# A change to a kernel

A Trainium2 kernel in raw Bass. Each change is traced through the code before it is run; then its result is given, and at the end why.

## The inputs

From the reference program:

~~~python
D_MODEL = 1024
BATCH = 1
SEQ = 1024
DEPTH = 2
DEC_BATCH = 8
DEC_SEQ = 16
PAST_LEN = 1024
CHUNK = 64
N_MIXERS = 2
N_ATT_LAYERS = (DEPTH + 1) // 2
N_MLP_LAYERS = DEPTH // 2
N_HEADS = 8
QK_NOPE_DIM = 128
QK_ROPE_DIM = 64
V_HEAD_DIM = 128
Q_LORA_RANK = 384
KV_LORA_RANK = 256
ROPE_THETA = 10000.0
Q_BLOCK = 128
SGU_CHUNK = 128
SGU_WIDTH = D_MODEL
SGU_GROUPS = 8
SGU_GROUP_DIM = SGU_WIDTH // SGU_GROUPS
D_FF = 4 * D_MODEL
EPS = 1e-6
kernel_name = 'hybrid_mla_chunkmlp_streaming_step'
_drawn_inputs = setup_inputs
def setup_inputs(seed: int = 0) -> dict:
    key = jax.random.key(seed)
    ks = iter(jax.random.split(key, 48))
    def nrm(shape, scale):
        return jax.random.normal(next(ks), shape, jnp.float32) * scale
    def gain(shape):
        return 1.0 + nrm(shape, 0.05)
    NA, NB = N_ATT_LAYERS, N_MLP_LAYERS
    return {
        'x_prompt': nrm((BATCH, SEQ, D_MODEL), 1.0),
        'x_sample': nrm((DEC_BATCH, DEC_SEQ, D_MODEL), 1.0),
        'cache_ckv': nrm((NA, DEC_BATCH, PAST_LEN, KV_LORA_RANK), 1.0),
        'cache_kpe': nrm((NA, DEC_BATCH, PAST_LEN, QK_ROPE_DIM), 1.0),
        'c_prompt': nrm((BATCH, D_MODEL), 1.0),
        'c_sample': nrm((DEC_BATCH, D_MODEL), 1.0),
        'ada_w': nrm((DEPTH, D_MODEL, 6 * D_MODEL), 0.5 * D_MODEL ** -0.5),
        'ada_b': nrm((DEPTH, 6 * D_MODEL), 0.02),
        'norm1_g': gain((DEPTH, D_MODEL)),
        'norm2_g': gain((DEPTH, D_MODEL)),
        'ffn_w1': nrm((DEPTH, D_MODEL, D_FF), D_MODEL ** -0.5),
        'ffn_w2': nrm((DEPTH, D_FF, D_MODEL), D_FF ** -0.5),
        'mla_w_in': nrm((NA, D_MODEL, Q_LORA_RANK + KV_LORA_RANK + QK_ROPE_DIM), D_MODEL ** -0.5),
        'mla_g_qa': gain((NA, Q_LORA_RANK)),
        'mla_g_kva': gain((NA, KV_LORA_RANK)),
        'mla_w_q_up': nrm((NA, Q_LORA_RANK, N_HEADS * (QK_NOPE_DIM + QK_ROPE_DIM)), Q_LORA_RANK ** -0.5),
        'mla_w_uk': nrm((NA, KV_LORA_RANK, N_HEADS, QK_NOPE_DIM), KV_LORA_RANK ** -0.5),
        'mla_w_uv': nrm((NA, KV_LORA_RANK, N_HEADS, V_HEAD_DIM), KV_LORA_RANK ** -0.5),
        'mla_g_qn': gain((NA, QK_NOPE_DIM)),
        'mla_g_qr': gain((NA, QK_ROPE_DIM)),
        'mla_g_kn': gain((NA, QK_NOPE_DIM)),
        'mla_g_kr': gain((NA, QK_ROPE_DIM)),
        'mla_w_o': nrm((NA, N_HEADS * V_HEAD_DIM, D_MODEL), (N_HEADS * V_HEAD_DIM) ** -0.5),
        'cm_w_in': nrm((NB, D_MODEL, 2 * SGU_WIDTH), D_MODEL ** -0.5),
        'cm_g_v': gain((NB, SGU_WIDTH)),
        'cm_w_s': nrm((NB, SGU_GROUPS, SGU_CHUNK, SGU_CHUNK), SGU_CHUNK ** -0.5),
        'cm_b_s': gain((NB, SGU_GROUPS, SGU_CHUNK)),
        'cm_w_o': nrm((NB, SGU_WIDTH, D_MODEL), SGU_WIDTH ** -0.5),
    }
def setup_inputs(seed=0):
    import zlib
    import numpy as np
    out = dict(_drawn_inputs(seed))
    spreads = {}
    factors = {'cache_ckv': 3.66,
     'cache_kpe': 6.95,
     'mla_g_qa': 8.0,
     'mla_g_qn': 8.0,
     'mla_g_qr': 8.0,
     'mla_g_kn': 8.0,
     'cm_b_s': 5.901}
    for name, (base, spread) in spreads.items():
        noise = np.random.default_rng([zlib.crc32(name.encode()), seed]).standard_normal(out[name].shape)
        drawn = base * np.exp(spread * noise) if base else spread * noise
        out[name] = __import__('jax').numpy.asarray(drawn.astype(out[name].dtype))
    for name, factor in factors.items():
        out[name] = (out[name] * factor).astype(out[name].dtype)
    return out
~~~

## The kernel

This version passes the check below. Parts that the changes do not touch are left out, as marked.

~~~python
from contextlib import ExitStack
import numpy as np
import concourse.bass as bass
from concourse import mybir
F32 = mybir.dt.float32
F32R = mybir.dt.float32r
BF16 = mybir.dt.bfloat16
ALU = mybir.AluOpType
ACT = mybir.ActivationFunctionType
AX = mybir.AxisListType
P = 128
D = 1024
KT = D // P
SEQ = 1024
NB = 8
TS = 16
# ... lines 17 to 20 left out
DN, DR = 128, 64
QL, KL = 384, 256
A_W = QL + KL + DR
PAST = 1024
# ... lines 25 to 57 left out
class Steps:
# ... lines 59 to 65 left out
    def run(self, ins):
        self.then(ins)
        self.done()
# ... lines 69 to 72 left out
def f(ap):
    return ap.bitcast(F32)
# ... lines 75 to 107 left out
def latent_phase(nc, psum, io, ident, c_silu, far, cqT, ckvT, krT, ahead):
# ... lines 109 to 112 left out
    with Phase(nc, "lat") as ph:
        raw = ph.sb("raw", [P, RR, FRONT])
        w_hi = ph.sb("w_hi", [P, KT, A_W], F32R)
        w_lo = ph.sb("w_lo", [P, KT, A_W], F32R)
# ... lines 117 to 168 left out
        def w_raw(k, n):
# ... lines 170 to 172 left out
        with nc.Block() as block:
# ... lines 174 to 245 left out
            def _(act):
# ... lines 247 to 276 left out
                def latT_split(t):
                    cols = slice(tiles[t] * P, (tiles[t] + 1) * P)
# ... lines 279 to 314 left out
            def _(dve):
# ... lines 316 to 366 left out
                def latT_split(t):
                    cols = slice(tiles[t] * P, (tiles[t] + 1) * P)
# ... lines 369 to 475 left out
def prompt_attention_phase(nc, psum, io, ident, c_silu, cqT, ckvT, krT, ahead):
    PAIRS = H // 2
    QT = QL // P
    T = SEQ // P
    GR = T // 2
    N = 2 * 2 * GR
# ... lines 482 to 489 left out
    before = [sum(len(c) for c in chunks[:n]) for n in range(N + 1)]
# ... lines 491 to 494 left out
    with Phase(nc, "patt") as ph:
# ... lines 496 to 534 left out
        exp_ready = ph.sem("exp_ready")
# ... lines 536 to 540 left out
        o_ready = ph.sem("o_ready")
# ... lines 542 to 554 left out
        with nc.Block() as block:
# ... lines 556 to 831 left out
            def _(pe):
# ... lines 833 to 888 left out
                def values(p, g):
                    j, s = g // GR, g % 2
                    pe.wait_ge(pT_ready, p * C + (2 + before[2 * g + 2]))
                    pe.wait_ge(o_ready, p * GN + (g + 1))
# ... lines 893 to 932 left out
class Ahead:
# ... lines 934 to 970 left out
    def split_lo(self, dve, p, i):
        (hi, lo), raw = ((self.wq, self.q_raw), (self.wkv, self.kv_raw))[i]
        dve.wait_ge(self.w_hi_ready, p * 2 + (i + 1))
        dve.tensor_tensor(lo[:], raw[:], f(hi[:]), ALU.subtract).then_inc(self.w_ready, 1)
    def project(self, pe, p, t, cqT, ckvT, psum):
        QT, b, toks = QL // P, 2 * (t % 3), slice(t * P, (t + 1) * P)
        if t == 0:
            pe.wait_ge(self.w_ready, p * 2 + 1)
        for k in range(QT):
            mm3(pe, psum[:, b, 0:2 * (DN + DR)], cqT[0][:, k, toks], cqT[1][:, k, toks],
                self.wq[0][:, k, :], self.wq[1][:, k, :], k == 0, k == QT - 1)
        if t == 0:
            pe.wait_ge(self.w_ready, p * 2 + 2)
        for k in range(2):
            mm = mm3(pe, psum[:, b + 1, :], ckvT[0][:, k, toks], ckvT[1][:, k, toks],
                     self.wkv[0][:, k, :], self.wkv[1][:, k, :], k == 0, k == 1)
        mm.then_inc(self.proj_ready, 1)
    def load_query_weights(self, sp, io):
        for c in range(4):
            cols = slice(c * 2 * (DN + DR), (c + 1) * 2 * (DN + DR))
            sp.dma_start(self.wq_raw[:, :, cols], io["w_q"][:, :, cols]).then_inc(self.wq_in[c], 16)
# ... lines 992 to 999 left out
def sample_query_phase(nc, psum, io, ident, cqT, ckvT, krT, wuk, qe, qrT, s_new, ahead):
# ... lines 1001 to 1003 left out
    with Phase(nc, "sq") as ph:
# ... lines 1005 to 1021 left out
        w_hi, w_ready = ph.sem("w_hi"), ph.sem("w_ready")
        q_ready, sq_ready, ss_ready, r_ready = ph.sem("q_ready"), ph.sem("sq_ready"), ph.sem("ss_ready"), ph.sem("r_ready")
        qtok_ready, qT_raw, qT_ready = ph.sem("qtok_ready"), ph.sem("qT_raw"), ph.sem("qT_ready")
        qe_raw, qe_f_ready, qe_ready = ph.sem("qe_raw"), ph.sem("qe_f_ready"), ph.sem("qe_ready")
        k_ready, ksq_ready, kss_ready, kr_ready = ph.sem("k_ready"), ph.sem("ksq_ready"), ph.sem("kss_ready"), ph.sem("kr_ready")
# ... lines 1027 to 1033 left out
        with nc.Block() as block:
# ... lines 1035 to 1067 left out
            def _(act):
                def wq_split(c):
                    act.wait_ge(wq_in[c], 16)
                    act.activation(wq_hi[:, :, chunk(c)], wq_raw[:, :, chunk(c)], ACT.Copy).then_inc(w_hi, 1)
                def squares(c):
                    act.wait_ge(q_ready, c + 1)
                    act.activation(sq[:, c, :], psum[:, c, 0:2 * HW], ACT.Square).then_inc(sq_ready, 1)
# ... lines 1075 to 1079 left out
                for i in range(2):
                    act.wait_ge(wuk_in[i], 16)
                    act.activation(wuk[0][:, i, :], wuk_raw[:, i, :], ACT.Copy).then_inc(w_hi, 1)
                squares(2)
                squares(3)
                act.wait_ge(k_ready, 1)
# ... lines 1086 to 1102 left out
            def _(dve):
                step = Steps(dve, dve_step)
                def wq_split(c):
                    dve.wait_ge(w_hi, c + 1)
                    dve.tensor_tensor(wq_lo[:, :, chunk(c)], wq_raw[:, :, chunk(c)], f(wq_hi[:, :, chunk(c)]),
                                      ALU.subtract).then_inc(w_ready, 1)
                def sums(c):
                    dve.wait_ge(sq_ready, c + 1)
# ... lines 1111 to 1136 left out
                for i in range(2):
                    dve.wait_ge(w_hi, 4 + i + 1)
# ... lines 1139 to 1152 left out
                dve.tensor_copy(rn_wide[:], rs[:, 2, :].unsqueeze(2).to_broadcast([P, H, TS])).then_inc(wide_ready, 1)
# ... lines 1154 to 1158 left out
                dve.tensor_tensor(s_new[:], psum[:, 2, 0:P], s_nope[:], ALU.add).then_inc(done, 1)
            @block.tensor
            def _(pe):
# ... lines 1162 to 1172 left out
                mm.then_inc(k_ready, 1)
# ... lines 1174 to 1201 left out
def sample_attention_phase(nc, psum, io, ident, wuk, qe, qrT, s_new, a, ahead):
    T = PAST // P
# ... lines 1204 to 1208 left out
    with Phase(nc, "satt") as ph:
# ... lines 1210 to 1212 left out
        lT_hi, lT_lo = sb("lT_hi", 72, [P, 2, PAST], F32R), sb("lT_lo", 120, [P, 2, PAST], F32R)
        l_raw, l_new = sb("l_raw", 0, [P, T, KL]), sb("l_new", 24, [P, NB, KL])
        l_hi, l_lo = sb("l_hi", 8, [P, T, KL], F32R), sb("l_lo", 16, [P, T, KL], F32R)
        oT, wuv = sb("oT", 32, [P, 2, H, NB, TS]), sb("wuv", 40, [P, 2, H * DN])
# ... lines 1217 to 1219 left out
        st_nope = sb("st_nope", 67.5, [P, H, TS])
# ... lines 1221 to 1232 left out
        k_ready = ph.sem("k_ready")
        sq_ready = ph.sem("sq_ready")
# ... lines 1235 to 1240 left out
        exp_ready = ph.sem("exp_ready")
        inv_ready = ph.sem("inv_ready")
        l_hi_ready, l_ready = ph.sem("l_hi_ready"), ph.sem("l_ready")
# ... lines 1244 to 1246 left out
        o_ready, oT_raw = ph.sem("o_ready"), ph.sem("oT_raw")
# ... lines 1248 to 1258 left out
        with nc.Block() as block:
            @block.sync
            def _(sp):
                def load_l(b, q):
                    sp.dma_start(l_raw[:, 2 * q:2 * q + 2, :], io["cache"][b, :, 2 * q:2 * q + 2, :]
                                 ).then_inc(l_in[q], 16)
                def load_next(b, again):
                    for q in range(4):
                        sp.wait_ge(lT_ready, b * T + (2 * q + 2))
                        ahead.load_latents(sp, io, b + 1, q)
                        if again:
                            sp.wait_ge(l_ready, b * 4 + (q + 1 - 4))
                            load_l(b, q)
                        sp.wait_ge(k_ready, b * T + (8 + 2 * q + 2))
                        ahead.load_positions(sp, io, b + 1, q)
                for q in range(4):
                    load_l(0, q)
                sp.dma_start(wuv[:], io["w_uv"]).then_inc(const_in, 16)
# ... lines 1277 to 1285 stand in the diff
                        sp.wait_ge(a.wo_ready, k - n + 1)
                    sp.dma_start(a.w_raw[k % n][:], io["w_o0"][k]).then_inc(a.wo_in[k % n], 16)
                def load_m(t):
                    sp.dma_start(a.m[:, t % 2], mixT[:, :, tokens(t)]).then_inc(a.m_in[t % 2], 16)
                def load_x(t):
                    sp.dma_start(a.x[t][:], io["x"][t]).then_inc(a.x_in[t], 16)
# ... lines 1292 to 1297 stand in the diff
                for table, row in ((a.gate_t, GATE1), (a.scale_t, SCALE2), (a.shift_t, SHIFT2)):
                    load_table(sp, table, io["mod"], 0, row, 0, a.tab_in)
                for k in range(len(a.w_raw), KT):
                    load_wo(k)
                for t in (2, 3):
                    sp.wait_ge(a.m_ready, t - 1)
# ... lines 1304 to 1307 left out
            def _(pool):
                def rms(b, t, step):
                    c = t % 2
                    pool.wait_ge(ss_ready, b * T + (2 + t + 1))
                    step.run(pool.tensor_tensor(ms[:, c, :], ss[:, c, :], eps[:], ALU.add))
                    pool.wait_ge(st_ready, b * T + (t + 1))
                    pool.tensor_tensor(rn[:, c, :], ms[:, c, :], power[:], ALU.pow).then_inc(rn_ready, 1)
                def tail(b, q):
                    pool.wait_ge(l_hi_ready, b * 4 + (q + 1))
                    part = (slice(None), slice(2 * q, 2 * q + 2))
                    pool.tensor_tensor(l_lo[part], l_raw[part], f(l_hi[part]), ALU.subtract).then_inc(l_ready, 1)
                def body(b, prev, nxt):
# ... lines 1320 to 1332 left out
                pool.dma_start(l_new[0:TS, :, :], io["ckv_new"][SAMPLE].rearrange("(b t) l -> t b l", t=TS)
# ... lines 1334 to 1339 left out
                first_step.run(pool.tensor_scalar(a.ms[:, 0:1], a.ss[:, 0:1], 1.0 / D, EPS, ALU.mult, ALU.add))
                pool.tensor_tensor(a.rstd[:, 0:1], a.ms[:, 0:1], a.power, ALU.pow).then_inc(a.rstd_ready, 1)
            @block.scalar
            def _(act):
                def lT_split(b, t):
                    if t % 2 == 0:
                        act.wait_ge(lT_in[t // 2], b * 16 + 16)
                    act.wait_ge(k_ready, b * T + (t + 1))
                    keys = slice(t * P, (t + 1) * P)
                    act.activation(lT_hi[:, :, keys], lT_raw[:, :, keys], ACT.Copy).then_inc(lT_hi_ready, 1)
                def squares(b, t):
                    act.wait_ge(k_ready, b * T + (8 + t + 1))
# ... lines 1352 to 1354 left out
                    act.activation(sq[:, c, 0:2 * CW].rearrange("p (a n) -> p a n", a=2), psum[:, k:k + 2, 0:CW],
                                   ACT.Square).then_inc(sq_ready, 1)
                def evict_scores(b, half):
                    act.wait_ge(sb_raw, b * T + (2 + 4 * half + 4))
                    act.wait_ge(exp_ready, b + 1)
                    act.activation(s[:, half * 512:half * 512 + 512], psum[:, SB, :], ACT.Copy).then_inc(s_ready, 1)
                def before(b, slot):
                    if slot < 4:
                        part = (slice(None), slice(2 * slot, 2 * slot + 2))
                        act.wait_ge(l_in[slot], b * 16 + 16)
                        act.wait_ge(pv_ready, b + 1)
                        act.activation(l_hi[part], l_raw[part], ACT.Copy).then_inc(l_hi_ready, 1)
                    if slot in (4, 5):
                        c = slot - 4
                        act.wait_ge(pT_raw, b * 3 + (1 + c + 1))
                        act.activation(pT_hi[:, 4 * c:4 * c + 4, :], psum[:, PT, :].rearrange("p (k n) -> p k n", n=P),
                                       ACT.Copy).then_inc(pT_hi_ready, 1)
                    if slot == 6:
                        act.wait_ge(pT_raw, b * 3 + 4)
                        act.activation(pT_new[:], psum[:, PT, 0:P], ACT.Copy).then_inc(pT_hi_ready, 1)
                    if slot == 7:
                        act.wait_ge(pv_ready, b + 2)
                        act.wait_ge(inv_ready, b + 1)
                        act.activation(o[:], psum[:, PT, 0:KL], ACT.Copy, scale=inv[:]).then_inc(o_ready, 1)
                def after(b, slot):
                    if slot == 1:
                        evict_scores(b, 1)
                    if slot == 2:
                        act.wait_ge(max_ready, b + 1)
                        act.wait_ge(pT_raw, b * 3 + 1)
                        act.activation(pr[:, 0:KEYS], s[:], ACT.Exp, bias=neg[:], scale=SCALE,
                                       accum_out=total[:]).then_inc(exp_ready, 1)
                    if slot == 7:
                        act.wait_ge(oT_raw, b + 1)
                        for k in range(2):
                            last = act.activation(oT[:, k, :, b, :], psum[:, PT, k * P:(k + 1) * P].rearrange(
                                "p (h t) -> p h t", t=TS), ACT.Copy)
                        last.then_inc(oT_ready, 1)
                def body(b, prev, nxt):
                    for t in range(T):
                        if t + 2 < T:
                            lT_split(b, t + 2)
                        elif nxt:
# ... lines 1398 to 1403 stand in the diff
                        if t == 5:
# ... lines 1405 to 1414 stand in the diff
                        act.wait_ge(a.o_ready, t - 1)
# ... lines 1416 to 1436 stand in the diff
                act.sem_inc(oT_ready, 1)
                lT_split(0, 0)
                act.activation(wc_hi[:, :, 0:LAST], f(wuk[0][:, :, 2 * CW:]), ACT.Copy).then_inc(wc_set, 1)
# ... lines 1440 to 1448 left out
                split_m(2)
            @block.vector
            def _(dve):
                def lT_split(b, t):
                    keys = slice(t * P, (t + 1) * P)
                    dve.wait_ge(lT_hi_ready, b * T + (t + 1))
                    dve.tensor_tensor(lT_lo[:, :, keys], lT_raw[:, :, keys], f(lT_hi[:, :, keys]), ALU.subtract
                                      ).then_inc(lT_ready, 1)
                def place_queries(b):
                    dve.wait_ge(k_ready, b * T + 8)
                    dve.tensor_copy(wc_hi[:, :, LAST:], f(qe[0][:, :, b, :]))
                    dve.tensor_copy(wc_lo[:, :, LAST:], f(qe[1][:, :, b, :])).then_inc(wc_ready, 1)
                def sums(b, t):
                    dve.wait_ge(sq_ready, b * T + (2 + t + 1))
                    dve.reduce_sum(ss[:, t % 2, :], sq[:, t % 2, :].rearrange("p (h x) -> p h x", x=DN), AX.X
                                   ).then_inc(ss_ready, 1)
                def scores(b, t, step):
                    bank = psum[:, banks(t) + 2, :]
                    dve.wait_ge(rn_ready, b * T + (t + 1))
                    step.run(dve.scalar_tensor_tensor(
                        st_nope[:], bank[:, LAST:CW].rearrange("p (h t) -> p h t", t=TS), DN ** 0.5,
                        rn[:, t % 2, :].unsqueeze(2).to_broadcast([P, H, TS]), ALU.mult, ALU.mult))
                    dve.wait_ge(sb_raw, b * T + (t + 1))
# ... lines 1472 to 1480 stand in the diff
                        dve.wait_ge(exp_ready, b + 2)
                        dve.reciprocal(inv[:], total[:]).then_inc(inv_ready, 1)
                    if slot in (4, 5):
# ... lines 1484 to 1486 left out
                        dve.tensor_tensor(pT_lo[part], psum[:, PT, :].rearrange("p (k n) -> p k n", n=P), f(pT_hi[part]),
                                          ALU.subtract).then_inc(pT_ready, 1)
                def body(b, prev, nxt):
# ... lines 1490 to 1495 stand in the diff
                        elif nxt:
# ... lines 1497 to 1512 stand in the diff
                    dve.tensor_tensor(a.m_lo[t % 2][:], a.m[:, t % 2], f(a.m_hi[t % 2][:]), ALU.subtract
                                      ).then_inc(a.m_ready, 1)
# ... lines 1515 to 1530 stand in the diff
                    dve.wait_ge(a.o_ready, 1)
                    dve.tensor_tensor(h.rearrange("p (a n) -> p a n", a=2), psum[:, o_bank(0):o_bank(0) + 2, :],
# ... lines 1533 to 1536 left out
                    split_m(2)
# ... lines 1538 to 1547 left out
                place_queries(0)
# ... lines 1549 to 1552 left out
            def _(pe):
                def keys(b, t):
                    k, tile = banks(t), slice(t * P, (t + 1) * P)
                    pe.wait_ge(lT_ready, b * T + (t + 1))
                    pe.wait_ge(sq_ready, b * T + (t + 1))
# ... lines 1558 to 1569 left out
                    pe.matmul(psum[:, k + 2, CW:CW + P], kpeT[:, tile], qrT[:, b, :], start=True, stop=True
                              ).then_inc(k_ready, 1)
# ... lines 1572 to 1576 left out
                def before(b, slot):
                    if slot in (4, 5, 6):
                        c = slot - 4
                        if c == 0:
                            pe.wait_ge(exp_ready, b + 2)
                            pe.wait_ge(oT_ready, b + 1)
                        else:
                            pe.wait_ge(pT_ready, b * 2 + c)
                        for k in range(4 * c, min(4 * c + 4, T + 1)):
                            mm = pe.transpose(psum[:, PT, (k % 4) * P:(k % 4 + 1) * P], pr[:, k * P:(k + 1) * P], ident[:])
                        mm.then_inc(pT_raw, 1)
                def after(b, slot):
                    if slot < 2:
                        turn(b, T - 2 + slot)
                    if slot == 6:
                        pe.wait_ge(pT_hi_ready, b * 3 + 3)
                        pe.wait_ge(l_ready, b * 4 + 4)
                        pe.wait_ge(l_new_in, 16)
                        for k in range(T):
                            mm3(pe, psum[:, PT, 0:KL], pT_hi[:, k, :], pT_lo[:, k, :], l_hi[:, k, :], l_lo[:, k, :],
                                k == 0, False)
                        pe.matmul(psum[:, PT, 0:KL], pT_new[:], l_new[:, b, :], start=False, stop=True
                                  ).then_inc(pv_ready, 1)
                    if slot == 7:
                        pe.wait_ge(o_ready, b + 1)
                        for k in range(2):
                            mm = pe.transpose(psum[:, PT, k * P:(k + 1) * P], o[:, k * P:(k + 1) * P], ident[:])
                        mm.then_inc(oT_raw, 1)
                def body(b, prev, nxt):
                    for t in range(T):
                        if prev:
                            before(b - 1, t)
                        keys(b, t)
                        if prev:
                            after(b - 1, t)
                        if t >= 2:
                            turn(b, t - 2)
                def project(t, k):
                    if t == 0:
                        pe.wait_ge(a.wo_ready, k + 1)
# ... lines 1617 to 1636 stand in the diff
                pe.sem_inc(pv_ready, 1)
                streams(pe, body, tail)
                pe.wait_ge(const_in, 16)
                pe.wait_ge(oT_ready, 1 + NB)
                for h in range(H):
                    for k in range(2):
# ... lines 1643 to 1653 stand in the diff
ARENA = 128 + SCRATCH_BYTES + 4 * P + 4 * KT * 32
def place(nc, name, kb, shape, dt=F32):
    return nc.alloc_sbuf_tensor_at(name, list(shape), dt, offset=ARENA + int(kb * 1024))
# ... lines 1657 to 1676 left out
READ, EVICTED = JOBS[0::2], JOBS[1::2]
# ... lines 1678 to 1695 left out
    return (FIRST if t in FIRST else SECOND).index(t)
class Half:
    def __init__(self, nc, ph, layer):
# ... lines 1699 to 1704 stand in the diff
        self.w_hi, self.w_lo = sb("w_hi", w, [P, KT, D], F32R), sb("w_lo", w + 32, [P, KT, D], F32R)
        self.m_hi = [sb("m_hi0", m0, [P, KT, P], F32R), sb("m_hi1", 186, [P, KT, P], F32R)]
        self.m_lo = [sb("m_lo0", m0 + 4, [P, KT, P], F32R), sb("m_lo1", 190, [P, KT, P], F32R)]
# ... lines 1708 to 1711 left out
        self.w_raw = [sb(f"w_raw{i}", kb, [P, D]) for i, kb in enumerate(wo)]
        self.gate_t, self.scale_t, self.shift_t = (
            sb(n, kb, [P, D]) for n, kb in (("gate_t", 194), ("scale_t", 198), ("shift_t", 202)))
        small = sb("small", 218 + layer / 32, [P, 8])
# ... lines 1716 to 1735 left out
        def sem(name):
            return ph.sem(f"{name}{layer}")
        def sems(name, n):
            return ph.sems(f"{name}{layer}_", n)
        self.wo_in, self.m_in, self.x_in = sems("wo_in", len(self.w_raw)), sems("m_in", 2), sems("x_in", 2)
        self.tab_in, self.stab_in, self.sgate_in = sem("tab_in"), sem("stab_in"), sem("sgate_in")
        self.wo_hi_ready, self.wo_ready = sem("wo_hi_ready"), sem("wo_ready")
        self.m_hi_ready, self.m_ready, self.o_ready = sem("m_hi_ready"), sem("m_ready"), sem("o_ready")
# ... lines 1744 to 1752 left out
        self.sq_ready, self.sum_ready, self.sum3_ready = sem("sq_ready"), sem("sum_ready"), sem("sum3_ready")
# ... lines 1754 to 1757 left out
        self.sample_stored = sem("sample_stored") if layer == 0 else None
# ... lines 1759 to 1778 left out
        self.w_hi = [wv[:, :, 0], sb("wu_hi", 0, [P, KT, D], F32R)[:]]
        self.w_lo = [wv[:, :, 1], sb("wu_lo", 32, [P, KT, D], F32R)[:]]
# ... lines 1781 to 1826 left out
def mlp_stages(nc, psum, io, ident, c_silu, first):
# ... lines 1828 to 1830 left out
    with Phase(nc, "mlp") as ph, nc.Block() as block:
# ... lines 1832 to 1834 left out
        def _(sp):
            def load_m(a, t):
                if t >= 2:
                    sp.wait_ge(a.m_ready, t - 1)
# ... lines 1839 to 1843 left out
            def load_x(a, t):
# ... lines 1845 to 1847 left out
                sp.dma_start(a.x[t % 2][:], layer_io[a.layer][0][t]).then_inc(a.x_in[t % 2], 16)
            def store_x(a, t):
                sp.wait_ge(a.x_ready, t + 1)
                sp.dma_start(layer_io[a.layer][1][t], a.x[t % 2][:]).then_inc(a.x_stored[t % 2], 16)
            def load_wo(a, k):
# ... lines 1853 to 1855 left out
                sp.dma_start(a.w_raw[k % n][:], io[f"w_o{a.layer}"][k]).then_inc(a.wo_in[k % n], 16)
            def load_w1(a, s, i):
                sp.dma_start(a.w1_raw[i][:], io["w1"][a.layer, s * SF + i]).then_inc(a.w1_in[i], 16)
            def load_w2(a, s):
                for i, slots in enumerate(((B11, B12), (B21, B22))):
                    for half in range(2):
                        sp.dma_start(a.w2_raw[:, slots[half], :],
                                     io["w2"][a.layer, s * SF + i, :, half * 512:half * 512 + 512]).then_inc(a.w2_in, 16)
            def project_steps(a):
# ... lines 1865 to 1879 left out
                sp.wait_ge(a.o_ready, SAMPLE)
# ... lines 1881 to 1938 left out
            for b in range(NB):
                sp.dma_start(g.bs[b * TS:(b + 1) * TS, 1, :], io["b_sT"][0:TS, :]).then_inc(g.const_in, 16)
            sp.dma_start(g.g_v[:], io["cm_g_v"].partition_broadcast(P)).then_inc(g.const_in, 16)
            sp.wait_ge(g.ws_zero, 1)
            for b in range(NB):
                rows = slice(b * TS, (b + 1) * TS)
                sp.dma_start(g.ws[rows, 1, :, rows], io["w_sT"][0:TS, :, 0:TS]).then_inc(g.blocks_in, 16)
# ... lines 1946 to 1995 left out
            wait_stored(sp, a)
        @block.scalar
        def _(act):
# ... lines 1999 to 2005 stand in the diff
                    act.wait_ge(a.o_ready, t - 1)
                act.activation(a.m_hi[t % 2][:], a.m[:, t % 2], ACT.Copy).then_inc(a.m_hi_ready, 1)
            def squares(a, t):
# ... lines 2009 to 2082 left out
            def plain_slab(a, s, between=lambda n: None):
# ... lines 2084 to 2090 left out
                for j in range(N_S):
# ... lines 2092 to 2097 left out
                    act.wait_ge(a.sq_ready, s * U + (4 if j < 3 else U))
# ... lines 2099 to 2102 left out
            def project_steps(a, start):
# ... lines 2104 to 2110 left out
                act.wait_ge(a.m_ready, TT)
# ... lines 2112 to 2139 left out
            def split_w(n):
# ... lines 2141 to 2143 left out
                act.activation(g.w_hi[n // KT][:, n % KT, :], g.raw[n // KT][:, n % KT, :], ACT.Copy).then_inc(g.w_hi_ready, 1)
# ... lines 2145 to 2245 left out
        def _(pool):
# ... lines 2247 to 2265 left out
            def sums_3(a, s):
# ... lines 2267 to 2269 left out
                pool.wait_ge(a.sq_ready, s * U + U - 1)
                step.then(pool.tensor_tensor(x[:, S3, :], x[:, A21, :], x[:, A11, :], ALU.subtract))
                step.done()
                pool.wait_ge(a.sq_ready, s * U + U)
# ... lines 2274 to 2276 left out
                pool.tensor_tensor(x[:, S4, :], x[:, A12, :], x[:, S2, :], ALU.subtract).then_inc(a.sum3_ready, 1)
            def join(a):
                pool.wait_ge(a.added, ADDED)
                pool.wait_ge(a.read, FAST * N_READ)
                pool.wait_ge(a.sq_ready, FAST * U + U)
# ... lines 2282 to 2298 left out
            def store_acc(a, n):
# ... lines 2300 to 2305 left out
                pool.dma_start(layer_io[a.layer][1][t], a.rows(t), accum_op=ALU.add).then_inc(a.acc_stored[int(n >= 4)], 16)
            def store_out(a, t):
# ... lines 2308 to 2311 left out
                pool.dma_start(layer_io[a.layer][1][t], a.out[t][:], accum_op=ALU.add).then_inc(out_stored(a, t)[0], 16)
# ... lines 2313 to 2366 left out
        @block.vector
        def _(dve):
            def halves(t):
# ... lines 2370 to 2376 stand in the diff
                dve.tensor_tensor(a.m_lo[t % 2][:], a.m[:, t % 2], f(a.m_hi[t % 2][:]), ALU.subtract
                                  ).then_inc(a.m_ready, 1)
            def update(a, t):
# ... lines 2380 to 2383 left out
                dve.wait_ge(a.o_ready, t + 1)
# ... lines 2385 to 2402 left out
            def split_hT(a, t):
                for half in range(2):
                    dve.wait_ge(a.hT_hi_ready, 2 * t + half + 1)
                    part = (slice(None), slice(4 * half, 4 * half + 4), tokens(t))
                    dve.tensor_tensor(a.hT[1][part], psum[:, half, :].rearrange("p (k n) -> p k n", k=4),
                                      f(a.hT[0][part]), ALU.subtract).then_inc(a.hT_ready, 1)
            def split_w1_part(a, s, i, k0, k1):
                dve.wait_ge(a.w1_hi_ready, s * SF + (i + 1))
                return dve.tensor_tensor(a.w1_lo[i][:, k0:k1], a.w1_raw[i][:, k0:k1], f(a.w1_hi[i][:, k0:k1]), ALU.subtract)
            def split_w1(a, s, i):
                split_w1_part(a, s, i, 0, KT).then_inc(a.w1_ready, 1)
            def split_w2(a, s, n, slots, sums=True):
# ... lines 2415 to 2417 left out
                dve.tensor_tensor(a.w2_lo[:, slots, :], a.w2_raw[:, slots, :], f(a.w2_hi[:, slots, :]), ALU.subtract
                                  ).then_inc(a.w2_ready, 1)
            def w2_sums(a, s, step):
                w = a.w2_raw
                dve.wait_ge(a.w2_in, s * 64 + 64)
                step.run(dve.tensor_tensor(w[:, T1, :], w[:, B12, :], w[:, B11, :], ALU.subtract))
                step.then(dve.tensor_tensor(w[:, T3, :], w[:, B12, :], w[:, B22, :], ALU.subtract))
                step.run(dve.tensor_tensor(w[:, T2, :], w[:, B22, :], w[:, T1, :], ALU.subtract))
                dve.tensor_tensor(w[:, T4, :], w[:, B21, :], w[:, T2, :], ALU.subtract).then_inc(a.t_ready, 1)
            def square(a, s, u):
# ... lines 2428 to 2430 left out
                last.then_inc(a.sq_ready, 1)
            def sums_012(a, s, step, part):
                def x(slot):
                    return a.s012[:, :, slot, :]
                dve.wait_ge(a.sq_ready, s * U + (3 + part))
                if part == 0:
                    step.then(dve.tensor_tensor(x(S3), x(A21), x(A11), ALU.subtract))
                else:
                    step.done()
                    step.run(dve.tensor_tensor(x(S2), x(S3), x(A22), ALU.add))
                    dve.tensor_tensor(x(S1), x(S2), x(A11), ALU.add)
                    dve.tensor_tensor(x(S4), x(A12), x(S2), ALU.subtract).then_inc(a.sum_ready, 1)
# ... lines 2443 to 2482 left out
            def last_output(a, v):
                t, half = v // 2, v % 2
                dve.wait_ge(a.f_ready, FAST * N_JOBS + V + v + 1)
                cols = slice(half * 512, half * 512 + 512)
# ... lines 2487 to 2611 left out
            def split_w(n):
                dve.wait_ge(g.w_hi_ready, n + 1)
                dve.tensor_tensor(g.w_lo[n // KT][:, n % KT, :], g.raw[n // KT][:, n % KT, :], f(g.w_hi[n // KT][:, n % KT, :]),
                                  ALU.subtract).then_inc(g.w_ready, 1)
            def gate_hT(t):
                for half in range(2):
                    dve.wait_ge(g.hT_hi_ready, 2 * t + half + 1)
                    ks = slice(4 * half, 4 * half + 4)
                    dve.tensor_tensor(g.hT_lo[t % 2][:, ks, :], psum[:, half, :].rearrange("p (k n) -> p k n", k=4),
                                      f(g.hT_hi[t % 2][:, ks, :]), ALU.subtract).then_inc(g.hT_ready, 1)
# ... lines 2622 to 2674 left out
            split_m(a, 0)
            for k in range(KT - 1):
                split_wo(a, k)
            gated(SAMPLE - 1)
            split_wo(a, KT - 1)
            gated(SAMPLE)
            split_m(a, 1)
# ... lines 2682 to 2692 left out
        def _(pe):
            def product_half(a, t, half):
                cols = slice(half * 512, half * 512 + 512)
                for k in range(KT):
# ... lines 2697 to 2703 stand in the diff
                if t >= 2:
                    pe.wait_ge(a.gated, t - 1)
                product_half(a, t, 0)
                product_half(a, t, 1).then_inc(a.o_ready, 1)
# ... lines 2708 to 2716 left out
            def hidden(a, s, u, after=False):
# ... lines 2718 to 2720 left out
                if after and u == 0:
                    pe.wait_ge(a.evicted, s * N_EVICT - 3)
                if after and u == 1:
# ... lines 2724 to 2819 left out
            def gate_product(t, n):
                part = n // 2
                cols = slice((n % 2) * 512, (n % 2) * 512 + 512)
# ... lines 2823 to 2885 left out
            pe.wait_ge(a.m_ready, 1)
# ... lines 2887 to 2890 left out
            product_half(a, 0, 1).then_inc(a.o_ready, 1)
# ... lines 2892 to 2919 left out
def sample_phases(nc, psum, io, ident, cqT, ckvT, krT, ahead):
# ... lines 2921 to 2924 left out
    qrT, s_new = sb("qrT", 132, [P, NB, P]), sb("s_new", 212.5, [P, P])
# ... lines 2926 to 3021 left out
~~~

## The check

Each version is built for the chip and then run in the instruction-level simulator with its race detector on. The run must end, and the outputs must be finite and agree with the reference within bounds. A version can fail by a data race, a semaphore race, a deadlock, NaN or inf, wrong values, a read of memory that it has not written, or a refusal by the build. The simulator fills memory that was never written with NaN and refuses most reads of bytes that still belong to an earlier tile.

## Change 1, to the kernel above

~~~diff
--- before.py
+++ after.py
@@ -1277,9 +1277,6 @@
                 load_next(0, False)
                 with sp.Fori(1, NB - 1) as b:
                     load_next(b, True)
-                for q in range(4):
-                    sp.wait_ge(l_ready, (NB - 1) * 4 + (q + 1 - 4))
-                    load_l(NB - 1, q)
                 def load_wo(k):
                     n = len(a.w_raw)
                     if k >= n:
@@ -1292,6 +1289,9 @@
                 load_m(0)
                 for k in range(len(a.w_raw)):
                     load_wo(k)
+                for q in range(4):
+                    sp.wait_ge(l_ready, (NB - 1) * 4 + (q + 1 - 4))
+                    load_l(NB - 1, q)
                 load_m(1)
                 load_x(0)
                 load_x(1)
@@ -1398,6 +1398,9 @@
                             lT_split(b + 1, t + 2 - T)
                         if prev:
                             before(b - 1, t)
+                        if t == T - 1 and not nxt:
+                            split_wo(2)
+                            split_wo(3)
                         squares(b, t)
                         if prev:
                             after(b - 1, t)
@@ -1405,10 +1408,13 @@
                             evict_scores(b, 0)
                         if t == 5 and not nxt:
                             split_m(0)
+                        if t == T - 2 and not nxt:
+                            split_wo(0)
+                            split_wo(1)
                 def split_wo(k):
                     n = len(a.w_raw)
                     act.wait_ge(a.wo_in[k % n], 16 * (k // n + 1))
-                    act.activation(a.w_hi[:, k, :], a.w_raw[k % n][:], ACT.Copy).then_inc(a.wo_hi_ready, 1)
+                    act.activation(a.w_hi[:, a.wo_hi_at[k], :], a.w_raw[k % n][:], ACT.Copy).then_inc(a.wo_hi_ready, 1)
                 def split_m(t):
                     act.wait_ge(a.m_in[t % 2], 16 * (t // 2 + 1))
                     if t >= 2:
@@ -1416,21 +1422,21 @@
                     act.activation(a.m_hi[t % 2][:], a.m[:, t % 2], ACT.Copy).then_inc(a.m_hi_ready, 1)
                 def tail(b):
                     act.wait_ge(k_ready, b * T + 8 + T)
-                    for slot in range(T):
-                        if slot < 2:
-                            split_wo(slot)
+                    split_wo(4)
+                    split_wo(5)
+                    for slot in range(3):
                         before(b, slot)
-                        if slot == 2:
-                            split_wo(2)
-                        if slot == 7:
-                            split_wo(5)
-                            split_wo(6)
-                        after(b, slot)
-                        if slot in (4, 5):
-                            split_wo(slot - 1)
+                    after(b, 1)
+                    split_wo(6)
+                    before(b, 3)
+                    after(b, 2)
                     split_wo(7)
+                    before(b, 4)
                     act.wait_ge(ss_ready, b * T + T + 2)
                     split_m(1)
+                    for slot in range(5, T):
+                        before(b, slot)
+                        after(b, slot)
                 act.sem_inc(s_ready, 1)
                 act.sem_inc(sq_ready, 2)
                 act.sem_inc(exp_ready, 1)
@@ -1472,9 +1478,11 @@
                     dve.tensor_tensor(st[:, t % 2, :], bank[:, CW:CW + P], st_nope[:].rearrange("p h t -> p (h t)"),
                                       ALU.add).then_inc(st_ready, 1)
                 def tail(b, slot, step):
+                    if slot == 1:
+                        dve.wait_ge(exp_ready, b + 1)
+                        step.run(dve.tensor_copy(s[:, PAST:], s_new[:, bass.ts(b, TS)]))
                     if slot == 2:
                         dve.wait_ge(s_ready, b * 2 + 3)
-                        step.run(dve.tensor_copy(s[:, PAST:], s_new[:, bass.ts(b, TS)]))
                         step.run(dve.reduce_max(mx[:], s[:], AX.X))
                         dve.tensor_scalar(neg[:], mx[:], -SCALE, None, ALU.mult).then_inc(max_ready, 1)
                     if slot == 3:
@@ -1490,6 +1498,12 @@
                     step = Steps(dve, dve_step)
                     step.base = b * (T + 2) - (2 if prev else 0)
                     for t in range(T):
+                        if t == T - 1 and nxt:
+                            place_queries(b + 1)
+                        if t == T - 1 and not nxt:
+                            split_wo(1)
+                            dve.wait_ge(k_ready, b * T + 8 + T)
+                            split_wo(2)
                         sums(b, t)
                         if t + 2 < T:
                             lT_split(b, t + 2)
@@ -1497,16 +1511,15 @@
                             lT_split(b + 1, t + 2 - T)
                         if prev:
                             tail(b - 1, t + 1, step)
-                        if t == T - 1 and nxt:
-                            place_queries(b + 1)
                         if t == T - 2 and not nxt:
                             split_m(0)
+                            split_wo(0)
                         if t == T - 1 and not nxt:
-                            split_wo(0)
+                            split_wo(3)
                         scores(b, t, step)
                 def split_wo(k):
                     dve.wait_ge(a.wo_hi_ready, k + 1)
-                    dve.tensor_tensor(a.w_lo[:, k, :], a.w_raw[k % len(a.w_raw)][:], f(a.w_hi[:, k, :]), ALU.subtract
+                    dve.tensor_tensor(a.w_lo[:, k, :], a.w_raw[k % len(a.w_raw)][:], f(a.w_hi[:, a.wo_hi_at[k], :]), ALU.subtract
                                       ).then_inc(a.wo_ready, 1)
                 def split_m(t):
                     dve.wait_ge(a.m_hi_ready, t + 1)
@@ -1515,16 +1528,14 @@
                 def last_tail(b):
                     step = Steps(dve, dve_step)
                     step.base = b * (T + 2) + T
-                    split_wo(1)
                     for slot in range(T):
                         tail(b, slot, step)
-                        if slot == 2:
-                            split_wo(2)
-                        if slot in (4, 5):
-                            split_wo(slot - 1)
-                    for k in range(5, KT):
-                        split_wo(k)
-                    split_m(1)
+                        if slot in (1, 2, 3):
+                            split_wo(slot + 3)
+                        if slot == 3:
+                            split_wo(7)
+                        if slot == 4:
+                            split_m(1)
                 def first_tile():
                     h = a.h[:, 0, :]
                     dve.wait_ge(a.tab_in, 16 * N_TAB)
@@ -1617,20 +1628,28 @@
                     for half in range(2):
                         cols = slice(half * 512, half * 512 + 512)
                         mm = mm3(pe, psum[:, o_bank(t) + half, :], a.m_hi[t][:, k, :], a.m_lo[t][:, k, :],
-                                 a.w_hi[:, k, cols], a.w_lo[:, k, cols], k == 0, k == KT - 1)
+                                 a.w_hi[:, a.wo_hi_at[k], cols], a.w_lo[:, k, cols], k == 0, k == KT - 1)
                     return mm
                 def tail(b):
-                    for slot in range(T):
-                        before(b, slot)
-                        after(b, slot)
-                        if slot == 0:
-                            pe.wait_ge(sq_ready, b * T + T + 2)
-                            pe.wait_ge(a.m_ready, 1)
-                            project(0, 0)
-                        if slot == 1:
-                            project(0, 1)
-                        if slot in (4, 5):
-                            project(0, slot - 2)
+                    after(b, 0)
+                    pe.wait_ge(sq_ready, b * T + T + 2)
+                    pe.wait_ge(a.m_ready, 1)
+                    for k in range(3):
+                        project(0, k)
+                    after(b, 1)
+                    for k in range(3, 6):
+                        project(0, k)
+                    before(b, 4)
+                    project(0, 6)
+                    before(b, 5)
+                    project(0, 7).then_inc(a.o_ready, 1)
+                    before(b, 6)
+                    pe.wait_ge(a.m_ready, 2)
+                    project(1, 0)
+                    after(b, 6)
+                    project(1, 1)
+                    after(b, 7)
+                    project(1, 2)
                 pe.sem_inc(k_ready, 8)
                 pe.sem_inc(sb_raw, 2)
                 pe.sem_inc(pT_raw, 1)
@@ -1643,11 +1662,7 @@
                         mm = pe.matmul(psum[:, h // 4, (h % 4) * P:(h % 4 + 1) * P], wuv[:, k, h * DN:(h + 1) * DN],
                                        oT[:, k, h].rearrange("p b t -> p (b t)"), start=(k == 0), stop=(k == 1))
                 mm.then_inc(out_raw, 1)
-                for k in range(4, KT):
-                    mm = project(0, k)
-                mm.then_inc(a.o_ready, 1)
-                pe.wait_ge(a.m_ready, 2)
-                for k in range(KT):
+                for k in range(3, KT):
                     mm = project(1, k)
                 mm.then_inc(a.o_ready, 1)
 SCRATCH_BYTES = 4096
@@ -1699,6 +1714,7 @@
         def sb(name, kb, shape, dt=F32):
             return place(nc, f"half{layer}_{name}", kb, shape, dt)
         self.layer = layer
+        self.wo_hi_at = [(k + KT // 2) % KT if layer == 0 else k for k in range(KT)]
         hT, w = 0, 72
         m0, w1, s0, wo = ((136, 146, 136, (146, 150, 178, 182, 170, 174)), (146, 136, 144, (136, 140, 170, 174)))[layer]
         self.hT = [sb("hT_hi", hT, [P, KT, NTOK], F32R), sb("hT_lo", hT + 36, [P, KT, NTOK], F32R)]
@@ -1999,7 +2015,7 @@
             def split_wo(a, k):
                 n = len(a.w_raw)
                 act.wait_ge(a.wo_in[k % n], 16 * (k // n + 1))
-                act.activation(a.w_hi[:, k, :], a.w_raw[k % n][:], ACT.Copy).then_inc(a.wo_hi_ready, 1)
+                act.activation(a.w_hi[:, a.wo_hi_at[k], :], a.w_raw[k % n][:], ACT.Copy).then_inc(a.wo_hi_ready, 1)
             def split_m(a, t):
                 act.wait_ge(a.m_in[t % 2], 16 * (t // 2 + 1))
                 if t >= 2:
@@ -2370,7 +2386,7 @@
                 return t.rearrange("p (a n) -> p a n", a=2)
             def split_wo(a, k):
                 dve.wait_ge(a.wo_hi_ready, k + 1)
-                dve.tensor_tensor(a.w_lo[:, k, :], a.w_raw[k % len(a.w_raw)][:], f(a.w_hi[:, k, :]), ALU.subtract
+                dve.tensor_tensor(a.w_lo[:, k, :], a.w_raw[k % len(a.w_raw)][:], f(a.w_hi[:, a.wo_hi_at[k], :]), ALU.subtract
                                   ).then_inc(a.wo_ready, 1)
             def split_m(a, t):
                 dve.wait_ge(a.m_hi_ready, t + 1)
@@ -2697,7 +2713,7 @@
                     if t == 0 and half == 0:
                         pe.wait_ge(a.wo_ready, k + 1)
                     mm = mm3(pe, psum[:, o_bank(t) + half, :], a.m_hi[t % 2][:, k, :], a.m_lo[t % 2][:, k, :],
-                             a.w_hi[:, k, cols], a.w_lo[:, k, cols], k == 0, k == KT - 1)
+                             a.w_hi[:, a.wo_hi_at[k], cols], a.w_lo[:, k, cols], k == 0, k == KT - 1)
                 return mm
             def product(a, t):
                 pe.wait_ge(a.m_ready, t + 1)
~~~

### Trace

**Step 1. The hunks in order.**
- sync: the four `load_l(NB - 1, q)`, with their `l_ready` waits, move behind `load_m(0)` and six `load_wo`. Touches `l_raw`, `a.m`, `a.w_raw`.
- scalar body: in the last body `split_wo(0)`, `(1)` go at the end of t=6, and `(2)`, `(3)` before `squares` at t=7.
- scalar `split_wo`: the high half goes to slot `wo_hi_at[k]`.
- scalar tail: new order of splits, l splits, scores, exp and `split_m(1)`.
- vector tail: the `s_new` copy moves to slot 1 behind an `exp_ready` wait.
- vector body: `place_queries` moves ahead of `sums`; splits 0 to 3 are spread, with a `k_ready` wait.
- vector `split_wo` and `last_tail`: permuted read, splits 4 to 7 and `split_m(1)` moved.
- tensor: permuted read, rewritten tail, `a.o_ready` earlier, part of `project(1, k)` before the output product.
- `Half`: `wo_hi_at`. mlp: three uses of it.

**Step 2. Is the permutation used everywhere?** For layer 0, k=0..7 maps to 4,5,6,7,0,1,2,3; layer 1 maps to itself. Both scalar splits write `wo_hi_at[k]`, both vector splits read it, and `project` and `product_half` read it. `w_lo` stays at k everywhere, and `mm3` pairs `m_hi[:, k]` with both. The contraction keeps its terms.

**Step 3. Bytes of the split weights.** `w_hi` slots are 4 KiB from 72, `w_lo` from 104. `lT_hi` is 8 KiB at 72..80, so slots 0 and 1, now k=4 and 5. The scalar tail waits `k_ready >= 72` (7*8+8+8) before them; initial 8 plus 64 tiles is 72, so all key products are done. `lT_lo` at 120..128 is `w_lo` 4 and 5, written in `last_tail` after the vector queue's same wait. Early writes are high halves 88..104 and low halves 104..112, before the last `keys`; 112..120 follow the added wait. The occupants of 88..120 are left out, so those four early high halves are not closed by a printed line.

**Step 4. Can the six weight loads start too soon?** They used to follow `l_ready >= 28`. They now follow only `load_next(6)`, whose last wait is `k_ready >= 64`: batch 6's keys are finished. `place_queries(7)` also starts at 64 and reads `qe`. Targets are 146..154 and 170..186 KiB; the place of `qe` is left out, as is `a.m`'s. An overlap would be a race; none is printed. `l_raw` keeps its own waits: 25 to 28 before each quarter's reload, which are batch 6's subtractions.

**Step 5. Reuse of `w_raw`.** `load_wo(6)` waits `wo_ready >= 1` and `load_wo(7)` waits 2. Those come after the vector reads, which come after the scalar reads. Scalar waits 32 on `wo_in[0]` and `wo_in[1]`. Each increment has one meaning.

**Step 6. Does the moved `s_new` copy overwrite scores still in use?** `exp_ready` starts at 1. `tail(b, 1)` waits b+1, so exp of batch b-1 has finished reading `s`. For b=0 it is met at once; for b=7 it needs 8, given by batch 6. The max at slot 2 runs after the copy's `step.run`. The step count per body stays eight scores plus two: body 0 ends at 8, body 1 bases at 8, body 7 at 68, last tail at 78. It agrees.

**Step 7. `place_queries` earlier.** For b+1=1 it waits `k_ready >= 16`, all keys of batch 0, so `wc` has no reader left. `keys(b, 7)` waits for squares of tile 5 by the printed line; nothing printed asks for `sums(b, 7)`. No cycle shows.

**Step 8. Last body, for deadlock.** Scalar t=6: `squares(7,6)` needs `k_ready` 71, then splits 0 and 1. Vector t=6 consumes split 0, then runs `scores(7,6)`. Vector t=7 takes split 1, waits 72, then split 2, which needs scalar to pass `before(6,7)`: `pv_ready` 8 from the tensor queue's slot 6, and `inv_ready` 7 from vector slot 3. Both are earlier in their queues. Splits 2 and 3 precede `squares(7,7)`, so `sums(7,7)` can follow.

**Step 9. The tail across queues.** Tensor: `turn(7,6)`, `sq_ready` 66, projects 0 to 2 need `wo_ready` 3, met inside the vector body. `turn(7,7)` gives `sb_raw` 66. Scalar splits 4 and 5, three l parts, then `evict_scores(7,1)` gives `s_ready` 17. Vector slot 1 copies and does split 4; slot 2 gives `max_ready` and split 5. Projects 3 to 5 follow. Scalar split 6 and `before(7,3)` precede exp, which gives `exp_ready` 9. Vector slot 3 then takes 6 and 7; scalar split 7 stands before `before(7,4)` and waits only for `load_wo(7)`. Tensor `before(7,4)` transposes, scalar and vector split it, `pT_ready` is 15. `before(7,5)` proceeds, and `project(0,7)` needs 8, already reached.

**Step 10. The remainder.** Scalar `split_m(1)` waits `ss_ready` 66, complete after `sums(7,7)`. Vector waits `m_hi_ready` 2, then slot 5 gives `pT_ready` 16. Tensor `before(7,6)`, `m_ready` 2, `project(1,0)`, then `pv` with `pT_hi_ready` 24 and `l_ready` 32. Slot 7 runs as before. The dropped before/after calls match no branch. No cycle found.

**Step 11. PSUM.** Project 0 is open while PT, SB and banks 0 and 1 are used, which the earlier order already did. New is project 1 open across the PT products and across the output products into banks 0 and 1. `o_bank` is left out. By the Trainium skill's page on PSUM, a `first_mm` clears the whole bank over the written quadrants, so sharing would lose sums. Since the mlp's `split_hT` reads banks 0 and 1 while products run on two alternating `o_bank` pairs, a pair in 2..5 is likely. The last reader of the upper tile's third bank, `scores(7,7)`, precedes `turn(7,7)`, which precedes project 1.

**Step 12. What did `a.o_ready >= 1` also protect?** It used to arrive after the output product, so it covered every tensor read of `pr`, `pT_*`, `oT` and `wuv`. Now it arrives before `before(7,6)`. `first_tile` waits on it and writes `a.h[:, 0]`. The place of `a.h`, and whether the vector queue waits `out_raw` before it, are left out. `split_m(2)` needs only tile 0's product, which the increment on `project(0,7)` does cover. This stays open as a possible race.

**Step 13. Weighing.** Counts, order and step bases hold, and the wait at 72 guards the known overlaps. Three matters rest on unseen addresses: the earlier weight loads, the early splits at 88..104, and the early `o_ready`. The layout of the permutation and the kept `ss_ready` and `k_ready` waits fit a consistent memory map. The riskiest printed access is the write of `w_hi` slots 0 and 1 over `lT_hi`, closed by `act.wait_ge(k_ready, b * T + 8 + T)`. The forecast is a pass; a data race is the next most likely result.

Verdict before the run: it passes the check (chance of passing: 69 in 100).

### Result

The version passed the check. It also gave the right result on a Trainium2 chip.

## Why change 1 passed

A near version failed with a data race:

~~~text
RaceCondition: Single-core race (core 0)
WRITE(half0_w_hi_8374) without proper synchronization with prior op READ(satt_lT_hi_8430) which is DVE instruction #1351, but this WRITE is only synchronized with DVE instructions through #1349.
Prior Instruction I-9523 : DVE TensorTensor wait:S[satt_lT_hi_ready]>=64 out=[dt.float32r@satt_lT_lo_8431_set+896:[[2048, 128], [1024, 2], [1, 128]]] in=[dt.float32@satt_lT_raw_64_set+896:[[2048, 128], [1024, 2], [1, 128]], dt.float32@satt_lT_hi_8430_set+896:[[2048, 128], [1024, 2], [1, 128]]] op=AluOpType.subtract  update:S[satt_lT_ready]++1
[cut]
~~~

From that version to this one (the hunks that bear on the fault; 7 others are left out):

~~~diff
--- before.py
+++ after.py
@@ -1415,5 +1415,5 @@
                     n = len(a.w_raw)
                     act.wait_ge(a.wo_in[k % n], 16 * (k // n + 1))
-                    act.activation(a.w_hi[:, k, :], a.w_raw[k % n][:], ACT.Copy).then_inc(a.wo_hi_ready, 1)
+                    act.activation(a.w_hi[:, a.wo_hi_at[k], :], a.w_raw[k % n][:], ACT.Copy).then_inc(a.wo_hi_ready, 1)
                 def split_m(t):
                     act.wait_ge(a.m_in[t % 2], 16 * (t // 2 + 1))
@@ -1712,4 +1715,5 @@
             return place(nc, f"half{layer}_{name}", kb, shape, dt)
         self.layer = layer
+        self.wo_hi_at = [(k + KT // 2) % KT if layer == 0 else k for k in range(KT)]
         hT, w = 0, 72
         m0, w1, s0, wo = ((136, 146, 136, (146, 150, 178, 182, 170, 174)), (146, 136, 144, (136, 140, 170, 174)))[layer]
~~~

The easiest break is the first high-half writes. `split_wo(0)` and `split_wo(1)` run on ScalarE at the end of t=6 in batch 7. The last wait on keys before them is in `squares(7, 6)`, `k_ready >= 71`. That covers keys tile 6, and through it only `lT_ready >= 63`. Tile 7's `lT_split`, which reads `lT_hi`, brings `lT_ready` to 64 and is not covered.

`lT_hi` lies at 72 to 80 KiB, and `w_hi` slots 0 and 1 are the same bytes. The near version wrote slot k directly. Its message names the prior read as the subtraction at `+896` (tile 7), with `wait:S[satt_lT_hi_ready]>=64`, DVE #1351, while the write was synchronized only through #1349. The message does not print the writing instruction; it is likely `split_wo(0)`.

Here `self.wo_hi_at` sends k=0 to 3 to slots 4 to 7, at 88 to 104 KiB. Slots 0 and 1 receive k=4 and 5, after ScalarE's `act.wait_ge(k_ready, b * T + 8 + T)`, which is 72. `keys(7, 7)` waits `lT_ready >= 64`, so this covers the tensor reads and the DVE read alike. The deciding rule, from the message, is that a write must be synchronized with the earlier read of its bytes; the addresses and waits come from the code.

The trace in hindsight. The forecast was right. Step 3 decided it: it places slots 0 and 1 over `lT_hi` and closes them with the wait for 72. It names only the key products; the DVE read is covered too, because `keys(7, 7)` waits `lT_ready >= 64`. One statement of step 11 is false: it has project 0 open while banks 0 and 1 are used, as in the earlier order. In the new tail `project(0, 7)` closes that group before `before(7, 6)`, and the output products into banks 0 and 1 come later, so only project 1 is open across them. The forecast did not rest on it. Steps 3, 4, 11 and 12 rested on left-out lines: the occupants of 88 to 120 KiB, the places of `qe`, `a.m` and `a.h`, `o_bank`, and what precedes `first_tile`. Step 11 guessed the banks ("is likely"). The passing run shows no race from the early loads, the early splits, the open group of `project(1, k)` or the earlier `a.o_ready`, and the chip run gave the right result.

To carry over. When a write into reused SBUF moves earlier, list every engine that reads the old bytes, and check that the last wait before the write covers each reader's final tile, not the one before it.
